# Start-up reordering: split first weight load, first hi/lo halves spread over ACT, Pool and DVE, and the vector transpose moved into the x-transpose loop

A Trainium2 kernel in raw Bass, reviewed for correctness before it was run.

## The reference

~~~python
import math
import jax
import jax.numpy as jnp
from jax import lax
import numpy as np
D_MODEL = 1024
BATCH = 1
SEQ = 512
DEPTH = 1
HEAD_DIM = 64
DIL_CONFIGS = ((128, 1), (512, 4), (2048, 16))
N_DIL_GROUPS = 3
DIL_HEADS = 4
DIL_WIDTH = DIL_HEADS * HEAD_DIM
MOBA_HEADS = 8
MOBA_WIDTH = MOBA_HEADS * HEAD_DIM
MOBA_BLOCK = 256
MOBA_TOPK = 3
MOBA_QCHUNK = 16
RMS_EPS = 1e-6
NEG_INF = -1e30
SPLIT_SIZES = (N_DIL_GROUPS * 3 * DIL_WIDTH, DIL_WIDTH, 3 * MOBA_WIDTH, MOBA_WIDTH, D_MODEL, D_MODEL)
IN_COLS = N_DIL_GROUPS * 3 * DIL_WIDTH + DIL_WIDTH + 4 * MOBA_WIDTH + 2 * D_MODEL
kernel_name = 'hybrid_dilated_moba_gated'
def alibi_slopes(n):
    return jnp.asarray(2.0 ** (-8.0 * np.arange(1, n + 1) / n), dtype=jnp.float32)
def rmsnorm(x, g):
    xf = x.astype(jnp.float32)
    y = xf * lax.rsqrt(jnp.mean(xf * xf, axis=-1, keepdims=True) + RMS_EPS)
    return (y * g.astype(jnp.float32)).astype(x.dtype)
def dilated_band_attention(q, k, v, window, dilation, slopes):
    B, S, H, Dh = q.shape
    d = dilation
    blk = window // dilation
    L = S // d
    nb = -(-L // blk)
    lp = nb * blk
    def to_res(t):
        t = t.astype(jnp.float32).reshape(B, L, d, H, Dh).transpose(0, 3, 2, 1, 4)
        t = jnp.pad(t, ((0, 0), (0, 0), (0, 0), (0, lp - L), (0, 0)))
        return t.reshape(B, H, d, nb, blk, Dh)
    def with_prev(t):
        prev = jnp.pad(t[:, :, :, :-1], ((0, 0), (0, 0), (0, 0), (1, 0), (0, 0), (0, 0)))
        return jnp.concatenate([prev, t], axis=4)
    qb = to_res(q)
    kk = with_prev(to_res(k))
    vv = with_prev(to_res(v))
    s = jnp.einsum('bhrnqd,bhrnkd->bhrnqk', qb, kk) * (Dh ** -0.5)
    qi = jnp.arange(blk)[:, None]
    kj = jnp.arange(2 * blk)[None, :]
    rel = blk + qi - kj
    blk_id = jnp.arange(nb)[:, None, None]
    valid = (rel >= 0) & (rel <= blk) & ((blk_id > 0) | (kj >= blk))
    bias = -slopes[:, None, None] * (rel * d).astype(jnp.float32)
    s = jnp.where(valid[None, None, None], s + bias[None, :, None, None], NEG_INF)
    m = jnp.max(s, axis=-1, keepdims=True)
    p = jnp.exp(s - m)
    den = jnp.sum(p, axis=-1)
    o = jnp.einsum('bhrnqk,bhrnkd->bhrnqd', p, vv) / den[..., None]
    lse = m[..., 0] + jnp.log(den)
    o = o.reshape(B, H, d, lp, Dh)[:, :, :, :L].transpose(0, 3, 2, 1, 4).reshape(B, S, H, Dh)
    lse = lse.reshape(B, H, d, lp)[:, :, :, :L].transpose(0, 3, 2, 1).reshape(B, S, H)
    return o, lse
def moba_attention(q, k, v, slopes):
    B, S, H, Dh = q.shape
    blk = MOBA_BLOCK
    nb = -(-S // blk)
    sp = nb * blk
    qc = MOBA_QCHUNK
    nch = sp // qc
    topk = min(MOBA_TOPK, nb)
    scale = Dh ** -0.5
    def prep(t):
        t = jnp.pad(t.astype(jnp.float32), ((0, 0), (0, sp - S), (0, 0), (0, 0)))
        return t.transpose(0, 2, 1, 3)
    qp, kp, vp = prep(q), prep(k), prep(v)
    kb = kp.reshape(B, H, nb, blk, Dh)
    vb = vp.reshape(B, H, nb, blk, Dh)
    kmean = jnp.mean(kb, axis=3)
    gate = jnp.einsum('bhtd,bhnd->bhtn', qp, kmean)
    qblk = jnp.arange(sp) // blk
    past = jnp.arange(nb)[None, :] < qblk[:, None]
    gate = jnp.where(past, gate, NEG_INF)
    _, sel = lax.top_k(gate, topk)
    sel_ok = sel < qblk[None, None, :, None]
    def chunks(t):
        return jnp.moveaxis(t.reshape(B, H, nch, qc, *t.shape[3:]), 2, 0)
    bidx = jnp.arange(B)[:, None, None, None]
    hidx = jnp.arange(H)[None, :, None, None]
    m = slopes[None, :, None, None]
    koff = jnp.arange(blk)
    def one_chunk(args):
        q_c, sel_c, ok_c, ci = args
        t_pos = ci * qc + jnp.arange(qc)
        c = (ci * qc) // blk
        k_sel = kb[bidx, hidx, sel_c]
        v_sel = vb[bidx, hidx, sel_c]
        s_pos = sel_c[..., None] * blk + koff
        d_sel = (t_pos[:, None, None] - s_pos).astype(jnp.float32)
        s_sel = jnp.einsum('bhqd,bhqnkd->bhqnk', q_c, k_sel) * scale - m[..., None] * d_sel
        s_sel = jnp.where(ok_c[..., None], s_sel, NEG_INF)
        k_own = lax.dynamic_index_in_dim(kb, c, axis=2, keepdims=False)
        v_own = lax.dynamic_index_in_dim(vb, c, axis=2, keepdims=False)
        d_own = t_pos[:, None] - (c * blk + koff)[None, :]
        s_own = jnp.einsum('bhqd,bhkd->bhqk', q_c, k_own) * scale - m * d_own.astype(jnp.float32)
        s_own = jnp.where(d_own >= 0, s_own, NEG_INF)
        s_all = jnp.concatenate([s_sel.reshape(B, H, qc, topk * blk), s_own], axis=-1)
        p = jax.nn.softmax(s_all, axis=-1)
        p_sel = p[..., :topk * blk].reshape(B, H, qc, topk, blk)
        p_own = p[..., topk * blk:]
        return (jnp.einsum('bhqnk,bhqnkd->bhqd', p_sel, v_sel)
                + jnp.einsum('bhqk,bhkd->bhqd', p_own, v_own))
    out = lax.map(one_chunk, (chunks(qp), chunks(sel), chunks(sel_ok), jnp.arange(nch)))
    out = jnp.moveaxis(out, 0, 2).reshape(B, H, sp, Dh)[:, :, :S]
    return out.transpose(0, 2, 1, 3)
def hybrid_layer(x, norm_g, w_in, b_merge, w_pa, w_pb, w_out):
    B, S, _ = x.shape
    h = rmsnorm(x, norm_g)
    proj = jnp.einsum('bsd,dc->bsc', h, w_in)
    offs = [int(o) for o in np.cumsum(SPLIT_SIZES)[:-1]]
    a_qkv, z_a, b_qkv, z_b, r_a, r_b = jnp.split(proj, offs, axis=-1)
    a_qkv = a_qkv.reshape(B, S, N_DIL_GROUPS, 3, DIL_HEADS, HEAD_DIM)
    slopes_a = alibi_slopes(N_DIL_GROUPS * DIL_HEADS).reshape(N_DIL_GROUPS, DIL_HEADS)
    outs, lses = [], []
    for g, (window, dilation) in enumerate(DIL_CONFIGS):
        o, lse = dilated_band_attention(a_qkv[:, :, g, 0], a_qkv[:, :, g, 1], a_qkv[:, :, g, 2],
                                        window, dilation, slopes_a[g])
        outs.append(o)
        lses.append(lse)
    wts = jax.nn.softmax(jnp.stack(lses, axis=0), axis=0)
    attn_a = jnp.sum(wts[..., None] * jnp.stack(outs, axis=0), axis=0).reshape(B, S, DIL_WIDTH)
    y_a = jnp.einsum('bsc,cd->bsd', attn_a.astype(x.dtype) * jax.nn.silu(z_a), w_pa)
    b_qkv = b_qkv.reshape(B, S, 3, MOBA_HEADS, HEAD_DIM)
    attn_b = moba_attention(b_qkv[:, :, 0], b_qkv[:, :, 1], b_qkv[:, :, 2],
                            alibi_slopes(MOBA_HEADS)).reshape(B, S, MOBA_WIDTH)
    y_b = jnp.einsum('bsc,cd->bsd', attn_b.astype(x.dtype) * jax.nn.silu(z_b), w_pb)
    merged = (jax.nn.sigmoid(r_a + b_merge[:D_MODEL]) * y_a
              + jax.nn.sigmoid(r_b + b_merge[D_MODEL:]) * y_b)
    return x + jnp.einsum('bsd,de->bse', merged, w_out)
def setup_inputs(seed: int = 0) -> dict:
    key = jax.random.key(seed)
    ks = jax.random.split(key, 8)
    x = jax.random.normal(ks[0], (BATCH, SEQ, D_MODEL), jnp.float32)
    norm_g = 1.0 + 0.05 * jax.random.normal(ks[1], (DEPTH, D_MODEL), jnp.float32)
    w_in = jax.random.normal(ks[2], (DEPTH, D_MODEL, IN_COLS), jnp.float32) * D_MODEL ** -0.5
    b_merge = 0.1 * jax.random.normal(ks[3], (DEPTH, 2 * D_MODEL), jnp.float32)
    w_pa = jax.random.normal(ks[4], (DEPTH, DIL_WIDTH, D_MODEL), jnp.float32) * DIL_WIDTH ** -0.5
    w_pb = jax.random.normal(ks[5], (DEPTH, MOBA_WIDTH, D_MODEL), jnp.float32) * MOBA_WIDTH ** -0.5
    w_out = jax.random.normal(ks[6], (DEPTH, D_MODEL, D_MODEL), jnp.float32) * D_MODEL ** -0.5
    final_g = 1.0 + 0.05 * jax.random.normal(ks[7], (D_MODEL,), jnp.float32)
    return {'x': x, 'norm_g': norm_g, 'w_in': w_in, 'b_merge': b_merge,
            'w_pa': w_pa, 'w_pb': w_pb, 'w_out': w_out, 'final_g': final_g}
def reference(x, norm_g, w_in, b_merge, w_pa, w_pb, w_out, final_g):
    for layer in range(DEPTH):
        x = hybrid_layer(x, norm_g[layer], w_in[layer], b_merge[layer],
                         w_pa[layer], w_pb[layer], w_out[layer])
    return rmsnorm(x, final_g)
_drawn_inputs = setup_inputs
def setup_inputs(seed=0):
    import zlib
    import numpy as np
    out = dict(_drawn_inputs(seed))
    spreads = {}
    factors = {'norm_g': 3.942, 'b_merge': 8.0}
    for name, (base, spread) in spreads.items():
        noise = np.random.default_rng([zlib.crc32(name.encode()), seed]).standard_normal(out[name].shape)
        drawn = base * np.exp(spread * noise) if base else spread * noise
        out[name] = jnp.asarray(drawn.astype(out[name].dtype))
    for name, factor in factors.items():
        out[name] = (out[name] * factor).astype(out[name].dtype)
    return out
~~~

## The kernel before

This version passed the check below.

Parts that the change does not touch are left out, as marked.

~~~python
from contextlib import ExitStack
import concourse.bass as bass
from concourse import mybir
import numpy as np
F32 = mybir.dt.float32
F32R = mybir.dt.float32r
I32 = mybir.dt.int32
ALU = mybir.AluOpType
ACT = mybir.ActivationFunctionType
AX = mybir.AxisListType
P = 128
SEQ = 512
D = 1024
TT = SEQ // P
KT_D = D // P
HD = 64
HU = 4
UW = HU * HD
EPS = 1e-6
BIG = 1e32
BAND, QUAD, HEX, FULL = range(4)
UNITS = [BAND, QUAD, HEX, FULL, FULL]
NU = len(UNITS)
NH = NU * HU
NDIL = 3
DIL = [1, 4, 16]
C_A = NDIL * 3 * UW
C_ZA = C_A
C_B = C_ZA + UW
C_ZB = C_B + 3 * 2 * UW
C_RA = C_ZB + 2 * UW
C_RB = C_RA + D
def slopes(n):
    return [float(np.float32(2.0 ** (-8.0 * (i + 1) / n))) for i in range(n)]
SLOPE = slopes(NDIL * HU) + slopes(2 * HU)
CHUNKS = []
# ... lines 37 to 43 left out
ND = D // P
for j in range(ND // 2):
    CHUNKS += [("ra", C_RA + 256 * j), ("rb", C_RB + 256 * j), ("y", 256 * j)]
NS = 2 * len(CHUNKS)
OUT_AT = len(CHUNKS) - 3
LOADS = [("w", c) for c in range(OUT_AT)] + [("out", 0), ("out", 1)] + \
        [("w", c) for c in range(OUT_AT, len(CHUNKS))] + [("out", 2), ("out", 3)]
NRAW = 3
WARM = 14
NRING = 4
LOAD_OF = {item: n for n, item in enumerate(LOADS)}
# ... lines 55 to 94 left out
HEADS = []
# ... lines 96 to 107 left out
SCORES = {scores_slot(h): h for h in range(NH)}
TURNS = {scores_slot(h) + 1: h for h in range(NH)}
VALUES = {scores_slot(h) + 2: h for h in range(NH)}
MISC = []
COEF = scores_slot(NDIL * HU - 1) + 3
# ... lines 113 to 115 left out
GATED_A = {NZ0 + 2: 0, NZ0 + 3: 1}
GATED_B = {NZ0 + 3 + c: c for c in range(4)}
GATED = [("a", 0), ("a", 1), ("b", 0), ("b", 1), ("b", 2), ("b", 3)]
assert COEF + 7 < NZ0 + 2
def gated_in(slot):
    return [n for n, (w, c) in enumerate(GATED)
            if (GATED_A if w == "a" else GATED_B).get(slot) == c]
def hybrid_layer_program(nc, x, norm_g, w_in, b_merge, w_pa, w_pb, w_out, final_g, out):
    stats_dram = nc.dram_tensor("stats_by_position", (SEQ, NDIL * 8), F32, kind="Internal").ap()
    top = ExitStack()
    with top:
        def sb(name, shape, dt, stack=top):
            return stack.enter_context(nc.sbuf_tensor(name, shape, dt))
        def sem(name):
            return top.enter_context(nc.semaphore(name))
# ... lines 131 to 149 left out
        hstack = ExitStack()
        hT_hi = sb("hT_hi", [P, KT_D, SEQ], F32R, hstack)
        hT_lo = sb("hT_lo", [P, KT_D, SEQ], F32R, hstack)
        xstack = ExitStack()
        xs = sb("xs", [P, TT, D], F32, xstack)
# ... lines 155 to 157 left out
        probs = sb("probs", [P, 2, 1280], F32, astack)
        KTs = sb("KTs", [P, 2, 2, SEQ], F32, astack)
        QTs = sb("QTs", [P, 2, 2, SEQ], F32, astack)
        Vs = sb("Vs", [P, 2, TT, UW], F32, astack)
        probsT = sb("probsT", [P, 2, 1280], F32, astack)
        o_dil = sb("o_dil", [P, NDIL, TT, UW], F32, astack)
        o_full = sb("o_full", [P, TT, 2 * UW], F32, astack)
        zf = sb("zf", [P, 6, SEQ], F32, astack)
        dil_T = sb("dil_T", [P, 2, SEQ], F32, astack)
        stats = sb("stats", [P, TT, NDIL * 8], F32, astack)
        stats3 = sb("stats3", [P, NDIL * TT, NDIL, 8], F32, astack)
# ... lines 169 to 182 left out
        res = sb("res", [P, 2, D], F32)
        gate = sb("gate", [P, 4, SEQ], F32)
        wo_a_hi = sb("wo_a_hi", [P, 5, D], F32R)
        wo_a_lo = sb("wo_a_lo", [P, 5, D], F32R)
        mrg_hi = sb("mrg_hi", [P, ND, SEQ], F32R)
        mrg_lo = sb("mrg_lo", [P, ND, SEQ], F32R)
        ysum = sb("ysum", [P, 2, SEQ], F32)
        ps = top.enter_context(nc.psum_tensor("ps", [P, 8, 512], F32))
        def ybank(n):
            return SB if ysteps(n) % 2 == 0 else TB
        SB, TB, PVB, MB = 2, 4, 6, 7
        OUT_BANKS = [6, 7, 0, 1, 2, 3, 4, 5]
        x_in = [sem(f"x_in{i}") for i in range(TT)]
        vec_in = sem("vec_in")
        fg_in = sem("fg_in")
        raw_in = [sem(f"raw_in{i}") for i in range(NRAW)]
        const_step = sem("const_step")
        consts_ready = sem("consts_ready")
        squared = sem("squared")
        act_chain = sem("act_chain")
        dve_chain = sem("dve_chain")
        var_ready = sem("var_ready")
        rstd_ready = sem("rstd_ready")
        x_scaled = sem("x_scaled")
        vecs_turned = sem("vecs_turned")
        gb_ready = sem("gb_ready")
        x_turned = sem("x_turned")
        hT_hi_ready = sem("hT_hi_ready")
        hT_lo_ready = sem("hT_lo_ready")
        hi_ready = sem("hi_ready")
        lo_ready = sem("lo_ready")
        wo_hi_ready = sem("wo_hi_ready")
        wo_lo_ready = sem("wo_lo_ready")
# ... lines 216 to 239 left out
        mrg_lo_ready = sem("mrg_lo_ready")
        out_ready = sem("out_ready")
        res_in = [sem(f"res_in{i}") for i in range(2)]
        res_added = sem("res_added")
        res_squared = sem("res_squared")
        out_var = sem("out_var")
        out_rstd = sem("out_rstd")
        out_done = sem("out_done")
        stored = [sem(f"stored{i}") for i in range(2)]
        w_in_t = w_in.rearrange("(k p) c -> p k c", p=P)
        w_pa_t = w_pa.rearrange("(k p) c -> p k c", p=P)
        w_pb_t = w_pb.rearrange("(k p) c -> p k c", p=P)
        w_out_t = w_out.rearrange("(k p) c -> p k c", p=P)
        x_t = x.rearrange("b (n p) d -> p (b n) d", p=P)
        out_t = out.rearrange("b (n p) d -> p (b n) d", p=P)
        def raw_waits(item):
            n = LOAD_OF[item]
            count = 0
            for m in range(n % NRAW, n + 1, NRAW):
                k, c = LOADS[m]
                count += 32 if k == "w" and CHUNKS[c][0] == "y" else 16
            return raw_in[n % NRAW], count
        def halves_before(n):
            return (2 * sum(1 for k, _ in LOADS[:n + 1] if k == "w"),
                    2 * sum(1 for k, _ in LOADS[:n + 1] if k == "out"))
        def raw_half(n):
            slot = LOAD_OF[("w", n // 2)] % NRAW
            kt = 6 if step_kind(n) == "y" else KT_D
            return raw[:, slot, 0:kt * 256].rearrange("p (k c) -> p k c", k=kt)[:, :, P * (n % 2):P * (n % 2) + P], kt
        def ring(t, n, kt):
            return t[:, n % NRING, 0:kt * P].rearrange("p (k c) -> p k c", k=kt)
        def raw_out(k):
            return raw[:, LOAD_OF[("out", k // 2)] % NRAW, D * (k % 2):D * (k % 2) + D]
        def wo(part, k):
            a, b = (wo_a_hi, wo_b_hi) if part == "hi" else (wo_a_lo, wo_b_lo)
            return a[:, k, :] if k < 5 else b[:, k - 5, :]
        def pair_ring(t, n):
            at = n // 2 * 2 % NRING
# ... lines 278 to 282 left out
        def residue_order(kind, t):
            return t if kind in (BAND, FULL) else t.rearrange("p (i r) -> p r i", r=TT)
        def residue_major(kind, t):
            return t if kind in (BAND, FULL) else t.rearrange("p (r i) -> p r i", r=TT)
        def nmin(h, i, n=1):
            if h.unit < NDIL:
# ... lines 289 to 300 left out
        def _(sp):
            for i in range(TT):
                sp.dma_start(xs[:, i, :], x_t[:, i, :]).then_inc(x_in[i], 16)
            for n, (k, c) in enumerate(LOADS):
                if n >= NRAW:
                    ring_n, out_n = halves_before(n - NRAW)
                    sp.wait_ge(hi_ready, ring_n)
                    sp.wait_ge(lo_ready, ring_n)
                    if out_n:
                        sp.wait_ge(wo_hi_ready, out_n)
                        sp.wait_ge(wo_lo_ready, out_n)
                slot, s = raw[:, n % NRAW, :], raw_in[n % NRAW]
                if k == "out":
                    sp.dma_start(slot.rearrange("p (k c) -> p k c", k=2), w_out_t[:, 2 * c:2 * c + 2, :]).then_inc(s, 16)
                elif CHUNKS[c][0] == "y":
                    at = CHUNKS[c][1]
                    dst = slot[:, 0:6 * 256].rearrange("p (k c) -> p k c", k=6)
                    sp.dma_start(dst[:, 0:2, :], w_pa_t[:, :, at:at + 256]).then_inc(s, 16)
                    sp.dma_start(dst[:, 2:6, :], w_pb_t[:, :, at:at + 256]).then_inc(s, 16)
                else:
                    at = CHUNKS[c][1]
                    sp.dma_start(slot.rearrange("p (k c) -> p k c", k=KT_D), w_in_t[:, :, at:at + 256]).then_inc(s, 16)
                if n == 3:
                    sp.dma_start(fg[:, :], final_g.partition_broadcast(P)).then_inc(fg_in, 16)
            sp.wait_ge(projected, NS - 2)
            for i in range(2):
                sp.dma_start(res[:, i, :], x_t[:, i, :]).then_inc(res_in[i], 16)
            for i in range(TT):
                sp.wait_ge(out_done, i + 1)
                sp.dma_start(out_t[:, i, :], res[:, i % 2, :]).then_inc(stored[i % 2], 16)
                if i + 2 < TT:
                    sp.wait_ge(stored[i % 2], 16)
                    sp.dma_start(res[:, i % 2, :], x_t[:, i + 2, :]).then_inc(res_in[i % 2], 16)
            for i in range(2):
                sp.wait_ge(stored[i], 32)
        @block.gpsimd
        def _(pool):
            steps = [0]
            def link(ins):
                ins.then_inc(const_step, 1)
                steps[0] += 1
                pool.wait_ge(const_step, steps[0])
            link(nc.gpsimd.memset(ident[:], 0.0))
            nc.gpsimd.affine_select(out=ident[:], in_=ident[:], compare_op=ALU.not_equal, fill=1.0, base=0,
                                    pattern=[[-1, P]], channel_multiplier=1).then_inc(consts_ready, 1)
            pool.wait_ge(consts_ready, 1)
            def lows(n):
                pool.wait_ge(hi_ready, n + 1)
                s, count = raw_waits(("w", n // 2))
                pool.wait_ge(s, count)
                if n >= NRING:
                    pool.wait_ge(projected, n - 2)
                src, kt = raw_half(n)
                nc.gpsimd.tensor_tensor(ring(w_lo, n, kt), src, ring(w_hi, n, kt).bitcast(F32),
                                        ALU.subtract).then_inc(lo_ready, 1)
            link(nc.gpsimd.iota(d_full[:], [[-1, 512]], base=384, channel_multiplier=1,
                                allow_small_or_imprecise_dtypes=True))
            link(nc.gpsimd.affine_select(out=d_full[:], in_=d_full[:], compare_op=ALU.is_ge, fill=BIG, base=384,
                                         pattern=[[-1, 512]], channel_multiplier=1))
            band = d_band[:].rearrange("p (a c) -> p a c", a=2)
            link(nc.gpsimd.iota(band, [[0, 2], [-1, 256]], base=P, channel_multiplier=1,
                                allow_small_or_imprecise_dtypes=True))
            link(nc.gpsimd.affine_select(out=band, in_=band, compare_op=ALU.is_ge, fill=BIG, base=P,
                                         pattern=[[0, 2], [-1, 256]], channel_multiplier=1))
            link(nc.gpsimd.affine_select(out=band, in_=band, compare_op=ALU.is_ge, fill=BIG, base=0,
                                         pattern=[[0, 2], [1, 256]], channel_multiplier=-1))
            link(nc.gpsimd.iota(d_quad[:], [[-4, P]], base=0, channel_multiplier=4,
                                allow_small_or_imprecise_dtypes=True))
            link(nc.gpsimd.affine_select(out=d_quad[:], in_=d_quad[:], compare_op=ALU.is_ge, fill=BIG, base=0,
                                         pattern=[[-1, P]], channel_multiplier=1))
            nc.gpsimd.iota(d_hex[:].bitcast(I32), [[-1, P]], base=0, channel_multiplier=1).then_inc(consts_ready, 1)
            pool.wait_ge(consts_ready, 2)
            for n in range(NS):
                lows(n)
        @block.tensor
        def _(pe):
            pe.wait_ge(consts_ready, 1)
            for _ in range(WARM):
                pe.matmul(ps[:, 0, 0:P], ident[:, :], ident[:, :], start=True, stop=True)
            pe.wait_ge(vec_in, 32)
            pe.transpose(ps[:, 7, 0:24], vecs[:, :], ident[0:24, 0:24]).then_inc(vecs_turned, 1)
            for i in range(TT):
                pe.wait_ge(x_scaled, i + 1)
                if i == 0:
                    pe.wait_ge(gb_ready, 1)
                for k in range(KT_D):
                    last = pe.transpose(ps[:, k, P * i:P * i + P], xs[:, i, P * k:P * k + P], ident[:, :])
                last.then_inc(x_turned, 1)
            def weights_wait(n):
                pe.wait_ge(hi_ready, n + 1)
                pe.wait_ge(lo_ready, n + 1)
            def term(out, k, kts, wh, wl, hh, hl):
                pe.matmul(out, wh, hh, start=(k == 0), stop=False)
                pe.matmul(out, wh, hl, start=False, stop=False)
                return pe.matmul(out, wl, hh, start=False, stop=(k == kts - 1))
            def step_pieces(n):
                kind = step_kind(n)
                def start():
                    weights_wait(n)
                    if kind == "v":
                        weights_wait(n // 2 * 2 + 1)
                    if kind == "y":
                        if ysteps(n) == 0:
                            pe.wait_ge(gated_hi, 6)
# ... lines 405 to 412 left out
                def column_tile(k):
                    if n < 2:
                        pe.wait_ge(hT_lo_ready, max(k, n) + 1)
                    last = term(ps[:, pbank(n), :], k, KT_D, ring(w_hi, n, KT_D)[:, k, :],
                                ring(w_lo, n, KT_D)[:, k, :], hT_hi[:, k, :], hT_lo[:, k, :])
                    if k == KT_D - 1:
                        last.then_inc(projected, 1)
                def value_rows(i, ks):
                    kind_u = UNITS[n // 6]
                    t = 2 * (n % 2) + i
                    for k in ks:
                        hh, hl = (rows_of(kind_u, h[:, k, :], t) for h in (hT_hi, hT_lo))
                        wh, wl = (pair_ring(w, n)[:, :, P * k:P * k + P] for w in (w_hi, w_lo))
                        o = ps[:, pbank(n), UW * i:UW * i + UW].rearrange("p (j c) -> p j c", j=2)
                        pe.matmul(o, hh, wh, start=(k == 0), stop=False)
                        pe.matmul(o, hl, wh, start=False, stop=False)
                        last = pe.matmul(o, hh, wl, start=False, stop=(k == KT_D - 1))
                    if i == 1 and ks[-1] == KT_D - 1:
                        last.then_inc(projected, 1)
                def branches(ks):
                    for k in ks:
                        b = k >= 2
                        last = term(ps[:, ybank(n) + b, :], k - 2 * b, 4 if b else 2, ring(w_hi, n, 6)[:, k, :],
                                    ring(w_lo, n, 6)[:, k, :], gat_hi[:, k, :], gat_lo[:, k, :])
                    if ks[-1] == 5:
                        last.then_inc(projected, 1)
# ... lines 439 to 460 left out
            def scores(h, f):
# ... lines 462 to 465 left out
                K, Q = (t[h.part:h.part + HD, u % 2, h.pair, :] for t in (KTs, QTs))
# ... lines 467 to 482 left out
            def values(h):
# ... lines 484 to 489 left out
                for i in range(TT):
                    mine = [(b, kt) for b, (q, kt, _) in enumerate(h.blocks) if q == i]
                    for b, kt in mine:
                        last = pe.matmul(ps[:, PVB, HD * i:HD * i + HD], probsT[:, h.n % 2, P * b:P * b + P],
                                         Vs[:, h.unit % 2, kt, HD * h.local:HD * h.local + HD],
                                         start=((b, kt) == mine[0]), stop=((b, kt) == mine[-1]))
                last.then_inc(valued, 1)
            for s in range(NS):
                between = []
                for m, (slot, what, at) in enumerate(MISC):
                    if slot == s:
                        between.append(lambda m=m, what=what, at=at: turn_misc(m, what, at))
                if s in VALUES:
# ... lines 503 to 515 left out
            for i in range(TT):
                banks = [OUT_BANKS[2 * i], OUT_BANKS[2 * i + 1]]
                if 2 in banks or 4 in banks:
                    pe.wait_ge(y_taken, ysteps(NS) - (4 in banks) * (ybank(NS - 1) != 4))
                if 0 in banks:
                    proj_taken_wait(pe, NS - 3)
                    proj_taken_wait(pe, NS - 4)
                if MB in banks:
                    pe.wait_ge(misc_taken, len(MISC))
                    pe.wait_ge(values_taken, NH)
                order = [(k, e) for k in range(KT_D) for e in range(2)] if i == 0 else \
                        [(k, e) for e in range(2) for k in range(KT_D)]
                for k, e in order:
                    if i == 0 and e == 0:
                        pe.wait_ge(wo_lo_ready, k + 1)
                        pe.wait_ge(wo_hi_ready, k + 1)
                        pe.wait_ge(mrg_hi_ready, k + 1)
                        pe.wait_ge(mrg_lo_ready, k + 1)
                    o, cols = ps[:, banks[e], :], slice(512 * e, 512 * e + 512)
                    mh, ml = mrg_hi[:, k, P * i:P * i + P], mrg_lo[:, k, P * i:P * i + P]
                    pe.matmul(o, mh, wo("hi", k)[:, cols], start=(k == 0), stop=False)
                    pe.matmul(o, mh, wo("lo", k)[:, cols], start=False, stop=False)
                    last = pe.matmul(o, ml, wo("hi", k)[:, cols], start=False, stop=(k == KT_D - 1))
                    if k == KT_D - 1:
                        last.then_inc(out_ready, 1)
        @block.scalar
        def _(act):
            def highs(n):
                s, count = raw_waits(("w", n // 2))
                act.wait_ge(s, count)
                if n >= NRING:
                    act.wait_ge(projected, n - 2)
                src, kt = raw_half(n)
                nc.scalar.copy(ring(w_hi, n, kt), src).then_inc(hi_ready, 1)
            def wo_highs(k):
                s, count = raw_waits(("out", k // 2))
                act.wait_ge(s, count)
                if k == 0:
                    act.wait_ge(gated_lo, 6)
                    act.wait_ge(gated_hi, 6)
                if k == 5:
                    act.wait_ge(projected, NS - 2)
                nc.scalar.copy(wo("hi", k), raw_out(k)).then_inc(wo_hi_ready, 1)
            act.dma_start(vecs[0:8, :], norm_g.rearrange("l (k p) -> (l k) p", p=P)).then_inc(vec_in, 16)
            act.dma_start(vecs[8:24, :], b_merge.rearrange("l (k p) -> (l k) p", p=P)).then_inc(vec_in, 16)
            act.wait_ge(consts_ready, 1)
            nc.scalar.activation(unread[:], ident[:, 0:1], ACT.Sqrt)
            for i in range(TT):
                act.wait_ge(x_in[i], 16)
                nc.scalar.activation(squares[:, i, :], xs[:, i, :], ACT.Square,
                                     accum_out=ss[:, i:i + 1]).then_inc(squared, 1)
                if i:
                    act.wait_ge(var_ready, i)
                    nc.scalar.activation(rstd[:, i - 1:i], rvar[:, i - 1:i], ACT.Sqrt).then_inc(rstd_ready, 1)
            act.wait_ge(var_ready, TT)
            nc.scalar.activation(rstd[:, TT - 1:TT], rvar[:, TT - 1:TT], ACT.Sqrt).then_inc(rstd_ready, 1)
            highs(0)
            highs(1)
            act.wait_ge(x_turned, TT)
            act.wait_ge(gb_ready, 1)
            for k in range(KT_D):
                nc.scalar.activation(hT_hi[:, k, :], ps[:, k, :], ACT.Copy,
                                     scale=gb[:, k:k + 1]).then_inc(hT_hi_ready, 1)
            def take_step(n):
                kind = step_kind(n)
                u, j = n // 6, n % 2
                src = ps[:, pbank(n), :]
                if kind in ("q", "v"):
                    act.wait_ge(projected, n + 1)
                    if kind == "q":
                        if u >= 2:
                            act.wait_ge(scored, HEADS[HU * (u - 1)].s0)
                        dst = QTs[:, u % 2, j, :]
                        nc.scalar.activation(residue_major(UNITS[u], dst), residue_order(UNITS[u], src), ACT.Copy,
                                             scale=HD ** -0.5).then_inc(proj_taken[pbank(n)], 1)
                    else:
                        if u >= 2:
                            act.wait_ge(valued, HU * (u - 1))
                        nc.scalar.copy(Vs[:, u % 2, 2 * j:2 * j + 2, :].rearrange("p t c -> p (t c)"),
                                       src).then_inc(proj_taken[pbank(n)], 1)
                elif kind == "z":
                    act.wait_ge(projected, n + 1)
                    nc.scalar.activation(zf[:, n - NZ0, :], src, ACT.Tanh, scale=0.5).then_inc(z_tanh, 1)
                elif kind in ("ra", "rb"):
                    act.wait_ge(projected, n + 1)
                    b = kind == "rb"
                    c = 2 * ((n - NR0) // 6) + j
                    if n < NR0 + 6:
                        act.wait_ge(turned, _t)
                    else:
                        act.wait_ge(merged, 2 * ((n - NR0) // 6))
                    nc.scalar.activation(gate[:, 2 * b + j, :], src, ACT.Tanh, scale=0.5,
                                         bias=hbias[:, 8 * b + c:8 * b + c + 1]).then_inc(proj_taken[pbank(n)], 1)
            def take_turns(h):
                for f in range(h.tfills):
                    if (h.t0 + f) % 2 == 0:
# ... lines 612 to 615 left out
                        nc.scalar.copy(probsT[:, h.n % 2, 512 * f:512 * f + n],
                                       ps[:, TB, 0:n]).then_inc(turn_taken[0], 1)
            def exps(h):
                for i, (at, n) in enumerate(h.rows):
# ... lines 620 to 634 left out
            def load_stats():
                act.wait_ge(stats_out, 16 * n_out[0])
                for g in range(NDIL):
                    for view, part in by_position(g):
                        dst = stats3[part, TT * g:TT * g + TT, :, :].rearrange("p n g c -> p n (g c)")
                        act.dma_start(dst, view).then_inc(stats_in, 16)
            def merged_high(n):
                d = ysteps(n)
                act.wait_ge(merged, d + 1)
                nc.scalar.copy(mrg_hi[:, d, :], ysum[:, d % 2, :]).then_inc(mrg_hi_ready, 1)
            for s in range(NS):
                if s:
                    take_step(s - 1)
                if s + 2 < NS:
                    highs(s + 2)
                if s and step_kind(s - 1) == "y":
                    merged_high(s - 1)
                if s == 2 * OUT_AT - 3:
                    for k in range(4):
                        wo_highs(k)
                if s >= NS - 2:
                    for k in (4, 5) if s == NS - 2 else (6, 7):
                        wo_highs(k)
                if s - 1 >= 0:
                    for n in gated_in(s - 1):
                        w, c = GATED[n]
                        if w == "a":
                            act.wait_ge(dil_gated, c + 1)
                        else:
                            act.wait_ge(misc_taken, [m[1:] for m in MISC].index(("b", c)) + 1)
                        t = c if w == "a" else 2 + c
                        nc.scalar.copy(gat_hi[:, t, :], zf[:, t, :]).then_inc(gated_hi, 1)
                if s in TURNS:
# ... lines 668 to 676 left out
                if s in SCORES:
                    exps(HEADS[SCORES[s]])
            merged_high(NS - 1)
            for i in range(TT):
                for e in range(2):
                    act.wait_ge(res_added, 2 * i + e + 1)
                    nc.scalar.activation(ps[:, OUT_BANKS[2 * i + e], :], res[:, i % 2, 512 * e:512 * e + 512],
                                         ACT.Square, accum_out=ss[:, 4 + 2 * i + e:5 + 2 * i + e]).then_inc(res_squared, 1)
                act.wait_ge(out_var, i + 1)
                nc.scalar.activation(rstd[:, 4 + i:5 + i], rvar[:, 4 + i:5 + i], ACT.Sqrt).then_inc(out_rstd, 1)
        @block.vector
        def _(dve):
            chain = [0]
            def link(ins):
                ins.then_inc(dve_chain, 1)
                chain[0] += 1
                dve.wait_ge(dve_chain, chain[0])
            dve.wait_ge(vecs_turned, 1)
            link(nc.vector.tensor_copy(gb[:], ps[:, 7, 0:24]))
            nc.vector.tensor_scalar(hbias[:], gb[:, 8:24], 0.5, None, ALU.mult).then_inc(gb_ready, 1)
            def scale_rows(i):
                dve.wait_ge(rstd_ready, i + 1)
                nc.vector.tensor_scalar(xs[:, i, :], xs[:, i, :], rstd[:, i:i + 1], None,
                                        ALU.mult).then_inc(x_scaled, 1)
            for i in range(TT):
                dve.wait_ge(squared, i + 1)
                link(nc.vector.tensor_scalar(var[:, i:i + 1], ss[:, i:i + 1], 1.0 / D, EPS, ALU.mult, ALU.add))
                nc.vector.reciprocal(rvar[:, i:i + 1], var[:, i:i + 1]).then_inc(var_ready, 1)
                if i:
                    scale_rows(i - 1)
            scale_rows(TT - 1)
            for k in range(KT_D):
                dve.wait_ge(hT_hi_ready, k + 1)
                nc.vector.scalar_tensor_tensor(out=hT_lo[:, k, :], in0=ps[:, k, :], scalar=gb[:, k:k + 1],
                                               in1=hT_hi[:, k, :].bitcast(F32), op0=ALU.mult,
                                               op1=ALU.subtract).then_inc(hT_lo_ready, 1)
            def wo_lows(k):
                dve.wait_ge(wo_hi_ready, k + 1)
                nc.vector.tensor_tensor(wo("lo", k), raw_out(k), wo("hi", k).bitcast(F32),
                                        ALU.subtract).then_inc(wo_lo_ready, 1)
            def take_step(n):
                kind, u, j = step_kind(n), n // 6, n % 2
                if kind == "k":
                    dve.wait_ge(projected, n + 1)
                    if u >= 2:
                        dve.wait_ge(scored, HEADS[HU * (u - 1)].s0)
                    nc.vector.tensor_copy(residue_major(UNITS[u], KTs[:, u % 2, j, :]),
                                          residue_order(UNITS[u], ps[:, pbank(n), :])).then_inc(proj_taken[pbank(n)], 1)
                elif kind == "z":
                    z = zf[:, n - NZ0, :]
                    dve.wait_ge(z_tanh, n - NZ0 + 1)
                    nc.vector.scalar_tensor_tensor(out=z, in0=z, scalar=1.0, in1=ps[:, pbank(n), :],
                                                   op0=ALU.add, op1=ALU.mult).then_inc(proj_taken[pbank(n)], 1)
            def take_misc(m, what, at):
                dve.wait_ge(misc_ready, m + 1)
                src = ps[:, MB, :]
                if what == "a":
                    c, g = at
                    acc = dil_T[:, c, :]
                    if g == 0:
                        nc.vector.tensor_copy(acc, src).then_inc(misc_taken, 1)
                    else:
                        dve.wait_ge(misc_taken, m)
                        acc = residue_order(g, acc)
                        nc.vector.tensor_tensor(acc, residue_major(g, src), acc, ALU.add).then_inc(misc_taken, 1)
                else:
                    z = zf[:, 2 + at, :]
                    proj_taken_wait(dve, NZ0 + 2 + at)
                    nc.vector.tensor_tensor(z, src, z, ALU.mult).then_inc(misc_taken, 1)
            def gate_dilated(c):
                n = GATED.index(("a", c))
                m = [w == "a" and at == (c, NDIL - 1) for _, w, at in MISC].index(True)
                dve.wait_ge(misc_taken, m + 1)
                proj_taken_wait(dve, NZ0 + c)
                nc.vector.tensor_tensor(zf[:, c, :], dil_T[:, c, :], zf[:, c, :], ALU.mult).then_inc(dil_gated, 1)
            def gated_lows(n):
                w, c = GATED[n]
                t = c if w == "a" else 2 + c
                dve.wait_ge(gated_hi, n + 1)
                nc.vector.tensor_tensor(gat_lo[:, t, :], zf[:, t, :], gat_hi[:, t, :].bitcast(F32),
                                        ALU.subtract).then_inc(gated_lo, 1)
            def take_turns(h):
                for f in range(h.tfills):
                    if (h.t0 + f) % 2 == 1:
# ... lines 761 to 764 left out
                        nc.vector.tensor_copy(probsT[:, h.n % 2, 512 * f:512 * f + n],
                                              ps[:, TB + 1, 0:n]).then_inc(turn_taken[1], 1)
            def mask_fill(h, f):
                lo, hi, _ = h.fills[f]
# ... lines 769 to 782 left out
                nc.vector.scalar_tensor_tensor(out=dst, in0=dist, scalar=SLOPE[h.n], in1=src, op0=ALU.mult,
                                               op1=ALU.subtract).then_inc(masked, 1)
            def min_rows(h, k):
                i, n, f = h.minima[k]
                dve.wait_ge(masked, h.s0 + f + 1)
                at, w = h.rows[i]
                src = probs[:, h.n % 2, at:at + n * w].rearrange("p (i c) -> p i c", i=n)
                nc.vector.tensor_reduce(nmin(h, i, n), src, AX.X, ALU.min).then_inc(min_ready, 1)
            def softmax_in(h):
                k = 0
# ... lines 793 to 800 left out
            def take_values(h):
                dve.wait_ge(valued, h.n + 1)
                src = ps[:, PVB, 0:UW].rearrange("p (t c) -> p t c", t=TT)
                if h.unit < NDIL:
                    dst = o_dil[:, h.unit, :, HD * h.local:HD * h.local + HD]
                    nc.vector.tensor_copy(dst, src).then_inc(values_taken, 1)
                else:
                    n = h.n - NDIL * HU
                    dve.wait_ge(exp_ready, TT * (h.n + 1))
                    link(nc.vector.reciprocal(frec[:, n, :], fsum[:, n, :]))
                    nc.vector.tensor_tensor(o_full[:, :, HD * n:HD * n + HD], src,
                                            frec[:, n, :].unsqueeze(2).broadcast_to([P, TT, HD]),
                                            ALU.mult).then_inc(values_taken, 1)
            def coef_begin():
                dve.wait_ge(stats_in, 16 * NDIL)
# ... lines 816 to 818 left out
                nc.vector.tensor_tensor(gdif[:], gmin[:].unsqueeze(2).broadcast_to([P, NDIL * TT, NDIL, HU]),
                                        stats3[:, :, :, 0:HU], ALU.subtract).then_inc(gdif_ready, 1)
            def coef_end():
                dve.wait_ge(gexp_ready, 1)
# ... lines 823 to 830 left out
            def scale_group(g):
# ... lines 832 to 834 left out
                nc.vector.tensor_tensor(o, o, c.unsqueeze(2).broadcast_to([P, TT * HU, HD]),
                                        ALU.mult).then_inc(o_scaled, 1)
            def merge(n):
                d, j = ysteps(n), n % 2
# ... lines 839 to 847 left out
                nc.vector.scalar_tensor_tensor(out=g, in0=g, scalar=1.0, in1=ps[:, ybank(n) + 1, :], op0=ALU.add,
                                               op1=ALU.mult).then_inc(y_taken, 1)
                dve.wait_ge(y_taken, d + 1)
                acc = ysum[:, d % 2, :]
                nc.vector.tensor_tensor(acc, acc, g, ALU.add).then_inc(merged, 1)
                dve.wait_ge(mrg_hi_ready, d + 1)
                nc.vector.tensor_tensor(mrg_lo[:, d, :], acc, mrg_hi[:, d, :].bitcast(F32),
                                        ALU.subtract).then_inc(mrg_lo_ready, 1)
            dve.wait_ge(consts_ready, 2)
            apart = d_hex[:].bitcast(I32)
# ... lines 858 to 892 left out
            for i in range(TT):
                dve.wait_ge(res_in[i % 2], 16 * (i // 2 + 1))
                r = res[:, i % 2, :]
                for e in range(2):
                    half = r[:, 512 * e:512 * e + 512]
                    dve.wait_ge(out_ready, 2 * i + e + 1)
                    nc.vector.scalar_tensor_tensor(out=half, in0=ps[:, OUT_BANKS[2 * i + e], :], scalar=0.25,
                                                   in1=half, op0=ALU.mult, op1=ALU.add).then_inc(res_added, 1)
                dve.wait_ge(res_squared, 2 * i + 2)
                a = 4 + 2 * i
                link(nc.vector.tensor_tensor(var[:, 4 + i:5 + i], ss[:, a:a + 1], ss[:, a + 1:a + 2], ALU.add))
                link(nc.vector.tensor_scalar(var[:, 4 + i:5 + i], var[:, 4 + i:5 + i], 1.0 / D, EPS,
                                             ALU.mult, ALU.add))
                nc.vector.reciprocal(rvar[:, 4 + i:5 + i], var[:, 4 + i:5 + i]).then_inc(out_var, 1)
                dve.wait_ge(out_rstd, i + 1)
                nc.vector.scalar_tensor_tensor(out=r, in0=r, scalar=rstd[:, 4 + i:5 + i], in1=fg[:], op0=ALU.mult,
                                               op1=ALU.mult).then_inc(out_done, 1)
_INS = ["x", "norm_g", "w_in", "b_merge", "w_pa", "w_pb", "w_out", "final_g"]
_FLAT = {"w_in", "w_pa", "w_pb", "w_out"}
def kernel(**inputs):
# ... lines 913 to 916 left out
    for name in _INS:
# ... lines 918 to 921 left out
        args.append(nc.dram_tensor(f"in_{name}", a.shape, mybir.dt.from_np(a.dtype), kind="ExternalInput").ap())
    out = nc.dram_tensor("out_0", (1, SEQ, D), F32, kind="ExternalOutput").ap()
# ... lines 924 to 927 left out
~~~

## The change

The change shortens the head of the kernel. The first weight chunk arrives as two half-width DMAs, each with its own semaphore, so its first half can be rounded before the second lands. Pool makes the high part of half 1 and DVE the low part of half 0, which takes work off ACT and Pool at the point where the first projection waits for them. The transpose of `norm_g` and `b_merge` moves behind the second x tile into an unused corner of bank 7, and each x tile's statistics, root and scaling now run back to back.

~~~diff
--- before.py
+++ after.py
@@ -195,8 +195,9 @@
         x_in = [sem(f"x_in{i}") for i in range(TT)]
         vec_in = sem("vec_in")
         fg_in = sem("fg_in")
         raw_in = [sem(f"raw_in{i}") for i in range(NRAW)]
+        first_half_in = [sem(f"first_half_in{i}") for i in range(2)]
         const_step = sem("const_step")
         consts_ready = sem("consts_ready")
         squared = sem("squared")
         act_chain = sem("act_chain")
@@ -251,14 +252,16 @@
         w_pb_t = w_pb.rearrange("(k p) c -> p k c", p=P)
         w_out_t = w_out.rearrange("(k p) c -> p k c", p=P)
         x_t = x.rearrange("b (n p) d -> p (b n) d", p=P)
         out_t = out.rearrange("b (n p) d -> p (b n) d", p=P)
-        def raw_waits(item):
+        def raw_waits(item, half=0):
+            if item == ("w", 0):
+                return first_half_in[half], 16
             n = LOAD_OF[item]
             count = 0
             for m in range(n % NRAW, n + 1, NRAW):
                 k, c = LOADS[m]
-                count += 32 if k == "w" and CHUNKS[c][0] == "y" else 16
+                count += 0 if m == 0 else 32 if k == "w" and CHUNKS[c][0] == "y" else 16
             return raw_in[n % NRAW], count
         def halves_before(n):
             return (2 * sum(1 for k, _ in LOADS[:n + 1] if k == "w"),
                     2 * sum(1 for k, _ in LOADS[:n + 1] if k == "out"))
@@ -318,9 +321,14 @@
                     sp.dma_start(dst[:, 0:2, :], w_pa_t[:, :, at:at + 256]).then_inc(s, 16)
                     sp.dma_start(dst[:, 2:6, :], w_pb_t[:, :, at:at + 256]).then_inc(s, 16)
                 else:
                     at = CHUNKS[c][1]
-                    sp.dma_start(slot.rearrange("p (k c) -> p k c", k=KT_D), w_in_t[:, :, at:at + 256]).then_inc(s, 16)
+                    dst = slot.rearrange("p (k c) -> p k c", k=KT_D)
+                    if n == 0:
+                        sp.dma_start(dst[:, :, 0:P], w_in_t[:, :, at:at + P]).then_inc(first_half_in[0], 16)
+                        sp.dma_start(dst[:, :, P:256], w_in_t[:, :, at + P:at + 256]).then_inc(first_half_in[1], 16)
+                    else:
+                        sp.dma_start(dst, w_in_t[:, :, at:at + 256]).then_inc(s, 16)
                 if n == 3:
                     sp.dma_start(fg[:, :], final_g.partition_broadcast(P)).then_inc(fg_in, 16)
             sp.wait_ge(projected, NS - 2)
             for i in range(2):
@@ -345,9 +353,9 @@
                                     pattern=[[-1, P]], channel_multiplier=1).then_inc(consts_ready, 1)
             pool.wait_ge(consts_ready, 1)
             def lows(n):
                 pool.wait_ge(hi_ready, n + 1)
-                s, count = raw_waits(("w", n // 2))
+                s, count = raw_waits(("w", n // 2), n % 2)
                 pool.wait_ge(s, count)
                 if n >= NRING:
                     pool.wait_ge(projected, n - 2)
                 src, kt = raw_half(n)
@@ -369,24 +377,30 @@
             link(nc.gpsimd.affine_select(out=d_quad[:], in_=d_quad[:], compare_op=ALU.is_ge, fill=BIG, base=0,
                                          pattern=[[-1, P]], channel_multiplier=1))
             nc.gpsimd.iota(d_hex[:].bitcast(I32), [[-1, P]], base=0, channel_multiplier=1).then_inc(consts_ready, 1)
             pool.wait_ge(consts_ready, 2)
-            for n in range(NS):
+            pool.wait_ge(hi_ready, 1)
+            pool.wait_ge(first_half_in[1], 16)
+            src, kt = raw_half(1)
+            nc.gpsimd.tensor_copy(ring(w_hi, 1, kt), src).then_inc(hi_ready, 1)
+            pool.wait_ge(lo_ready, 1)
+            for n in range(1, NS):
                 lows(n)
         @block.tensor
         def _(pe):
             pe.wait_ge(consts_ready, 1)
             for _ in range(WARM):
                 pe.matmul(ps[:, 0, 0:P], ident[:, :], ident[:, :], start=True, stop=True)
-            pe.wait_ge(vec_in, 32)
-            pe.transpose(ps[:, 7, 0:24], vecs[:, :], ident[0:24, 0:24]).then_inc(vecs_turned, 1)
             for i in range(TT):
                 pe.wait_ge(x_scaled, i + 1)
-                if i == 0:
-                    pe.wait_ge(gb_ready, 1)
                 for k in range(KT_D):
                     last = pe.transpose(ps[:, k, P * i:P * i + P], xs[:, i, P * k:P * k + P], ident[:, :])
                 last.then_inc(x_turned, 1)
+                if i == 1:
+                    pe.wait_ge(vec_in, 32)
+                    pe.transpose(ps[:, 7, SEQ - 24:SEQ], vecs[:, :], ident[0:24, 0:24]).then_inc(vecs_turned, 1)
+                if i == 2:
+                    pe.wait_ge(gb_ready, 1)
             def weights_wait(n):
                 pe.wait_ge(hi_ready, n + 1)
                 pe.wait_ge(lo_ready, n + 1)
             def term(out, k, kts, wh, wl, hh, hl):
@@ -540,9 +554,9 @@
                         last.then_inc(out_ready, 1)
         @block.scalar
         def _(act):
             def highs(n):
-                s, count = raw_waits(("w", n // 2))
+                s, count = raw_waits(("w", n // 2), n % 2)
                 act.wait_ge(s, count)
                 if n >= NRING:
                     act.wait_ge(projected, n - 2)
                 src, kt = raw_half(n)
@@ -563,15 +577,11 @@
             for i in range(TT):
                 act.wait_ge(x_in[i], 16)
                 nc.scalar.activation(squares[:, i, :], xs[:, i, :], ACT.Square,
                                      accum_out=ss[:, i:i + 1]).then_inc(squared, 1)
-                if i:
-                    act.wait_ge(var_ready, i)
-                    nc.scalar.activation(rstd[:, i - 1:i], rvar[:, i - 1:i], ACT.Sqrt).then_inc(rstd_ready, 1)
-            act.wait_ge(var_ready, TT)
-            nc.scalar.activation(rstd[:, TT - 1:TT], rvar[:, TT - 1:TT], ACT.Sqrt).then_inc(rstd_ready, 1)
+                act.wait_ge(var_ready, i + 1)
+                nc.scalar.activation(rstd[:, i:i + 1], rvar[:, i:i + 1], ACT.Sqrt).then_inc(rstd_ready, 1)
             highs(0)
-            highs(1)
             act.wait_ge(x_turned, TT)
             act.wait_ge(gb_ready, 1)
             for k in range(KT_D):
                 nc.scalar.activation(hT_hi[:, k, :], ps[:, k, :], ACT.Copy,
@@ -690,22 +700,25 @@
             def link(ins):
                 ins.then_inc(dve_chain, 1)
                 chain[0] += 1
                 dve.wait_ge(dve_chain, chain[0])
-            dve.wait_ge(vecs_turned, 1)
-            link(nc.vector.tensor_copy(gb[:], ps[:, 7, 0:24]))
-            nc.vector.tensor_scalar(hbias[:], gb[:, 8:24], 0.5, None, ALU.mult).then_inc(gb_ready, 1)
             def scale_rows(i):
                 dve.wait_ge(rstd_ready, i + 1)
                 nc.vector.tensor_scalar(xs[:, i, :], xs[:, i, :], rstd[:, i:i + 1], None,
                                         ALU.mult).then_inc(x_scaled, 1)
             for i in range(TT):
                 dve.wait_ge(squared, i + 1)
                 link(nc.vector.tensor_scalar(var[:, i:i + 1], ss[:, i:i + 1], 1.0 / D, EPS, ALU.mult, ALU.add))
                 nc.vector.reciprocal(rvar[:, i:i + 1], var[:, i:i + 1]).then_inc(var_ready, 1)
-                if i:
-                    scale_rows(i - 1)
-            scale_rows(TT - 1)
+                if i == 2:
+                    dve.wait_ge(vecs_turned, 1)
+                    link(nc.vector.tensor_copy(gb[:], ps[:, 7, SEQ - 24:SEQ]))
+                    nc.vector.tensor_scalar(hbias[:], gb[:, 8:24], 0.5, None, ALU.mult).then_inc(gb_ready, 1)
+                scale_rows(i)
+            dve.wait_ge(hi_ready, 1)
+            src, kt = raw_half(0)
+            nc.vector.tensor_tensor(ring(w_lo, 0, kt), src, ring(w_hi, 0, kt).bitcast(F32),
+                                    ALU.subtract).then_inc(lo_ready, 1)
             for k in range(KT_D):
                 dve.wait_ge(hT_hi_ready, k + 1)
                 nc.vector.scalar_tensor_tensor(out=hT_lo[:, k, :], in0=ps[:, k, :], scalar=gb[:, k:k + 1],
                                                in1=hT_hi[:, k, :].bitcast(F32), op0=ALU.mult,
~~~

## The check

The check is the build for the chip, then a run in the instruction-level simulator with its race detector on. The run must end, and the outputs must be finite and agree with the reference within bounds. The ways it can end:

A. it passes
B. a data race: two accesses to the same memory (SBUF, PSUM or DRAM) that nothing orders, a PSUM bank conflict among them
C. a semaphore race: a wait that different increments can meet, or an increment or clear that is not ordered with a wait and can change what the wait sees
D. deadlock or hang: instructions wait on each other for ever, whether the build finds the cycle, the simulator stops, or the run times out
E. NaN or inf turns up in an output or on the way
F. wrong values: finite, but they differ from the reference by more than the check allows
G. a read of memory that was never written or still holds another tile's data, or an access out of bounds
H. the build refuses the kernel: no space, an operand or instruction that the hardware rules do not allow, or a check of the builder such as low-precision accumulation
I. the chip stops the program with an error

## The review, before the run

**Bank 7 and `gb`.** The vector transpose now writes `ps[:, 7, SEQ - 24:SEQ]`, columns 488 to 511. Tiles 0 and 1 fill columns 0 to 255, and tile 3 later overwrites 384 to 511.
- DVE reads the corner in its `i == 2` trip, after `vecs_turned`. `link` waits for that copy before `scale_rows(2)`.
- PE cannot start tile 2 until `x_scaled` reaches 3, so no PE write to bank 7 meets the DVE read.
- Tile 3 also follows `pe.wait_ge(gb_ready, 1)`. Safe.

**Deadlock at the head.**
- ACT trip i needs `var_ready` i+1, which DVE gives before `scale_rows(i)` asks for `rstd_ready` i+1.
- PE gives `vecs_turned` after needing only `x_scaled` 2 from DVE.
- DVE's `hi_ready` 1 needs ACT's `highs(0)`, which needs only the earlier trips and `first_half_in[0]`. There is no cycle.

**First load.**
- Each half has its own semaphore and a wait for 16.
- `raw_waits` counts 0 for `m == 0`, so load 3 is awaited at `raw_in[0]` = 16, load 6 at 32, and so on. This matches what SP issues.
- The halves interleave in slot 0 but share no bytes, so ACT may read half 0 while half 1 lands.
- Load 3 reuses the slot after `hi_ready` 2 and `lo_ready` 2. The second covers Pool's read, and Pool's earlier wait on `lo_ready` 1 covers DVE's read.

**`lo_ready`.** It now has two producers, DVE for half 0 and Pool from half 1 on. `pool.wait_ge(lo_ready, 1)` stands before `lows(1)`, so the increments are totally ordered. Safe.

**`hi_ready`.** This deserves the least trust. It used to be incremented by ACT alone, so value n+1 meant that half n was done. It now has two producers:
- ACT `highs(0)` gives 1.
- Pool `nc.gpsimd.tensor_copy(ring(w_hi, 1, kt), src).then_inc(hi_ready, 1)` is meant to give 2.
- ACT `highs(2)`, at `s == 0` of the main loop, is meant to give 3.

Pool waits for ACT's first increment, but nothing makes ACT wait for Pool's. Before `highs(2)`, ACT waits on `x_turned`, `gb_ready` and `raw_in[1]` ≥ 16.
- The PE chain behind `x_turned` runs through `x_scaled` and DVE, and never through Pool's copy.
- `raw_in[1]` belongs to a different DMA, whose completion says nothing about Pool's copy.
- `n >= NRING` is false for n = 2, so there is no `projected` wait.

The value 2 can therefore come from `highs(0)` plus Pool's copy, or from `highs(0)` plus `highs(2)`. Pool's `lows(1)`, PE's `weights_wait(1)` and SP before load 3 all wait for 2.

In the second case Pool's subtract in `lows(1)` is no longer held by the completion of Pool's own copy of w_hi slot 1. PE and SP also wait on `lo_ready` 2, which comes from that same subtract.

By likely timing Pool wins, since ACT first makes eight 512-column copies of hT. Values would then be right in an ordinary run. The increments are still unordered, and a race detector judges that. In the lines shown, the older semaphores have one producer, producers ordered by a PE wait (`proj_taken`), or a wait for the full total (`vec_in` 32).

**Numerics and rules.**
- Pool's copy rounds F32 into F32R, as ACT's did, and Pool already wrote F32R in `w_lo`.
- DVE's subtract has the same operands as the Pool form it replaces.
- Slot 0 of `w_lo` and slot 1 of `w_hi` are rewritten only after `projected` 2 and 3.
- No uninitialised read appears.

A ordering wait for `hi_ready` ≥ 2 in ACT before `highs(2)`, or a separate semaphore for Pool's half, would close the gap.

Chances: A 15, B 7, C 72, D 2, E 1, F 1, G 1, H 1, I 0.

Forecast: C

## The result

The version failed with a semaphore race.

~~~text
SemaphoreRace: Activation (I-3404) increments semaphore 124:hi_ready from 2 to 3 and is not ordered after SP (I-61)'s wait for it >= 2, which can be met by Pool (I-217) (incremented it to 2) and also by this update: on hardware the wait may pass after either.
~~~

## The repair

A later version passed the same check. Against the failing version:

~~~diff
--- before.py
+++ after.py
@@ -551,18 +551,20 @@
                     pe.matmul(o, mh, wo("lo", k)[:, cols], start=False, stop=False)
                     last = pe.matmul(o, ml, wo("hi", k)[:, cols], start=False, stop=(k == KT_D - 1))
                     if k == KT_D - 1:
                         last.then_inc(out_ready, 1)
         @block.scalar
         def _(act):
             def highs(n):
                 s, count = raw_waits(("w", n // 2), n % 2)
                 act.wait_ge(s, count)
+                if n == 2:
+                    act.wait_ge(hi_ready, 2)
                 if n >= NRING:
                     act.wait_ge(projected, n - 2)
                 src, kt = raw_half(n)
                 nc.scalar.copy(ring(w_hi, n, kt), src).then_inc(hi_ready, 1)
             def wo_highs(k):
                 s, count = raw_waits(("out", k // 2))
                 act.wait_ge(s, count)
                 if k == 0:
                     act.wait_ge(gated_lo, 6)
~~~

## Why

**The lines.** Before the change, ACT alone raised `hi_ready`, so a value of n+1 meant that the high parts of halves 0 to n were done. The change removes `highs(1)` from ACT's start and gives that half to Pool: `nc.gpsimd.tensor_copy(ring(w_hi, 1, kt), src).then_inc(hi_ready, 1)`. The semaphore now has two producers.

**The order that exists.** ACT's `highs(0)` gives the value 1. Pool waits for it with `pool.wait_ge(hi_ready, 1)` and then adds its own increment. ACT's next increment is `highs(2)`, called through `highs(s + 2)` at s = 0.

Before that copy ACT waits for `x_turned`, `gb_ready` and, inside `highs`, `raw_in[1]` at 16. None of these comes from Pool's copy:
- `x_turned` and `gb_ready` come from PE and DVE.
- `raw_in[1]` belongs to load 1, whereas Pool's copy waits for `first_half_in[1]`, which belongs to load 0.
- The `projected` wait does not apply, because `n >= NRING` is false for n = 2.

So Pool's increment and ACT's second one are unordered.

**The message.** SP waits for at least 2 only before load 3. There `halves_before(n - NRAW)` is `halves_before(0)`, which is (2, 0); before load 4 it already asks for 4. In the simulated run Pool raised the count to 2 and ACT raised it "from 2 to 3".

Nothing forced that order. Had ACT come first, the count would have read 2 after `highs(0)` and `highs(2)`, with half 1 still missing. That is the checker's "can be met by Pool (I-217) (incremented it to 2) and also by this update". Pool's wait in `lows(1)` and PE's `weights_wait(1)` ask for the same value 2. The tool names only SP's wait, and the evidence does not say why that one came first.

**The repair.** It has one hunk, and both added lines belong to it: `if n == 2:` and `act.wait_ge(hi_ready, 2)` in `highs`. Before ACT's second increment the only possible sources are `highs(0)` and Pool's copy. The wait therefore holds ACT until Pool's copy has completed.

The three increments then run in one order: ACT, Pool, ACT. A count of 2 or more always includes Pool's half, whether a waiter passes at 2 or at 3. SP's wait need not come before ACT's increment, because passing later no longer changes what the wait proves. This cures the ambiguity and does not merely quiet the checker.

Later calls of `highs` need no such line. They follow on ACT in program order, and Pool never increments `hi_ready` again.

The added wait closes no cycle. Pool's copy needs `highs(0)`, which stands earlier on ACT, and `first_half_in[1]`, which SP issues without waiting. The repaired version passed.

**Not at fault.** The repair leaves alone the split load, the `raw_waits` counts, the moved vector transpose and DVE's low part of half 0. `lo_ready` also gained a second producer, but `pool.wait_ge(lo_ready, 1)` stands before `lows(1)`, so its increments are ordered.

**Not settled.** No run shows ACT overtaking Pool, nor what the outputs would have been. The time the new wait costs is not shown. A separate semaphore for Pool's half would also separate the two producers (not run).

## On a chip

The tool says that on hardware the wait may pass after either increment, but harm looks narrow. SP and PE also wait for `lo_ready` 2, which Pool's subtract gives after Pool's copy in program order, so an overtaking ACT would mainly remove the wait for completion between that copy and that subtract. The Trainium skill's GPSIMD Engine Reference says each Pool core handles its own partitions of successive instructions in turn, and these two instructions cover the same partitions. It does not say that a core's writes have landed before its next read. No run shows wrong data, so actual damage is unproven, and so is its absence.

## The review in hindsight

The review was right. The deciding step was to list the producers of `hi_ready` after the change and ask for an order in both directions: "Pool waits for ACT's first increment, but nothing makes ACT wait for Pool's." It then named the waits between `highs(0)` and `highs(2)`, looked at what stands behind `x_turned` and `raw_in[1]`, and found the two ways to reach 2. It named SP's wait before load 3 among the waiters, which is the one the tool reported, and its first proposed fix is the repair that was made.

It also kept likely timing apart from ordering: it expected Pool to win, as happened in the run, and still forecast the race.

One side remark goes further than the text. It counts `proj_taken` among semaphores "ordered by a PE wait" in the lines shown, yet `proj_taken_wait` itself and part of PE's start code are left out. The forecast did not rest on this.

## What to carry to other kernels

When one step of a counted series moves to another engine, the counter gains a second producer, and a value no longer names a step unless all increments stand in one order. Check both hand-overs: the new producer must be ordered after the old one's earlier increment, by its own wait or through another engine's, and the old one must be ordered in the same way after the new one's before it increments again. Here a run in which the increments happened to arrive in the intended order did not pass the checker; a wait that enforces the order did. DMA completions of another load that was issued without waiting for the increment do not supply that order.
